# A change to a kernel

A Trainium2 kernel in Tile. Each change is traced through the code before it is run; then its result is given, and at the end why.

## The inputs

From the reference program:

~~~python
D_MODEL = 2048
BATCH = 1
SEQ = 1024
DEPTH = 1
DEC_BATCH = 1
DEC_SEQ = 512
PAST_LEN = 128
N_MEM = 256
DIL_PAIRS = ((128, 1), (512, 4), (2048, 16))
N_DIL = 3
A_HEADS = 4
A_HD = 128
A_WIDTH = A_HEADS * A_HD
B_HEADS = 8
Q_LORA = 512
KV_LORA = 512
D_NOPE = 128
D_ROPE = 64
D_V = 128
B_WIDTH = B_HEADS * D_V
ROPE_BASE = 10000.0
Q_BLOCK = 128
C_HEADS = 4
C_HD = 128
C_WIDTH = C_HEADS * C_HD
D_MIX = A_WIDTH + B_WIDTH + C_WIDTH
N_BUCKETS = 32
MAX_DISTANCE = 1024
EPS = 1e-6
NEG = -1e30
IN_SIZES = (N_DIL * A_WIDTH, A_WIDTH, A_WIDTH, A_WIDTH,
            Q_LORA, KV_LORA, D_ROPE, B_WIDTH,
            C_WIDTH, C_WIDTH)
D_IN = sum(IN_SIZES)
kernel_name = 'hybrid_dilated_mla_memory_encoder'
_drawn_inputs = setup_inputs
def setup_inputs(seed: int = 0) -> dict:
    key = jax.random.key(seed)
    ks = jax.random.split(key, 16)
    def w(k, shape, fan_in):
        return jax.random.normal(k, shape, jnp.float32) * (fan_in ** -0.5)
    def gain(k, dim):
        return 1.0 + 0.01 * jax.random.normal(k, (DEPTH, dim), jnp.float32)
    return {
        'x_prompt': jax.random.normal(ks[0], (BATCH, SEQ, D_MODEL), jnp.float32),
        'x_sample': jax.random.normal(ks[1], (DEC_BATCH, DEC_SEQ, D_MODEL), jnp.float32),
        'mem_prompt': jax.random.normal(ks[2], (BATCH, N_MEM, D_MODEL), jnp.float32),
        'mem_sample': jax.random.normal(ks[3], (DEC_BATCH, N_MEM, D_MODEL), jnp.float32),
        'pre_gain': gain(ks[4], D_MODEL),
        'w_in': w(ks[5], (DEPTH, D_MODEL, D_IN), D_MODEL),
        'q_gain': gain(ks[6], Q_LORA),
        'w_uq': w(ks[7], (DEPTH, Q_LORA, B_HEADS * (D_NOPE + D_ROPE)), Q_LORA),
        'kv_gain': gain(ks[8], KV_LORA),
        'w_ukv': w(ks[9], (DEPTH, KV_LORA, B_HEADS * (D_NOPE + D_V)), KV_LORA),
        'mem_gain': gain(ks[10], D_MODEL),
        'w_mem_kv': w(ks[11], (DEPTH, D_MODEL, 2 * C_WIDTH), D_MODEL),
        'w_out': w(ks[12], (DEPTH, D_MIX, D_MODEL), D_MIX),
        'post_gain': gain(ks[13], D_MODEL),
        'rel_bias': 0.5 * jax.random.normal(ks[14], (N_BUCKETS, N_DIL * A_HEADS), jnp.float32),
    }
def setup_inputs(seed=0):
    import zlib
    import numpy as np
    out = dict(_drawn_inputs(seed))
    spreads = {}
    factors = {'pre_gain': 4.446, 'q_gain': 8.0, 'kv_gain': 8.0, 'mem_gain': 8.0, 'post_gain': 7.833}
    for name, (base, spread) in spreads.items():
        noise = np.random.default_rng([zlib.crc32(name.encode()), seed]).standard_normal(out[name].shape)
        drawn = base * np.exp(spread * noise) if base else spread * noise
        out[name] = __import__('jax').numpy.asarray(drawn.astype(out[name].dtype))
    for name, factor in factors.items():
        out[name] = (out[name] * factor).astype(out[name].dtype)
    return out
~~~

## The kernel

This version passes the check below. Parts that the changes do not touch are left out, as marked.

~~~python
from contextlib import ExitStack
import numpy as np
import concourse.bass as bass
import concourse.tile as tile
from concourse import mybir
from concourse.masks import make_identity
from concourse._compat import with_exitstack
F32 = mybir.dt.float32
F32R = mybir.dt.float32r
AF = mybir.ActivationFunctionType
ALU = mybir.AluOpType
AX = mybir.AxisListType
# ... lines 13 to 16 left out
P = 128
D = 2048
NC_D = D // P
T_P, T_S = 1024, 512
NT = T_P + T_S
N_MEM = 256
EPS = 1e-6
A_SCALE = 128 ** -0.5
# ... lines 25 to 29 left out
REQS = ((0, T_P), (T_P, T_S))
C_AQ, C_AK, C_AV, C_AG = 0, 1536, 2048, 2560
C_CQ, C_CKV, C_KR, C_BG = 3072, 3584, 4096, 4160
C_XQ, C_XG = 5184, 5696
# ... lines 34 to 52 left out
        self.at = {}
    def put(self, step, fn, *args):
        self.at.setdefault(step, []).append((fn, args))
    def run(self, step):
        for fn, args in self.at.pop(step, []):
            fn(*args)
@with_exitstack
def hybrid_layer(ctx: ExitStack, tc: tile.TileContext, x_prompt, x_sample, mem_prompt, mem_sample,
# ... lines 61 to 63 left out
    w_in, w_uq, w_ukv, w_mem_kv, w_out = (w[0] for w in (w_in, w_uq, w_ukv, w_mem_kv, w_out))
    x_rows = lambda t: (x_prompt[0, t:t + P, :] if t < T_P else x_sample[0, t - T_P:t - T_P + P, :])
    y_rows = lambda t: (y_prompt[0, t:t + P, :] if t < T_P else y_sample[0, t - T_P:t - T_P + P, :])
    consts = ctx.enter_context(tc.tile_pool(name="consts", bufs=1))
    dram = ctx.enter_context(tc.tile_pool(name="scratch", bufs=1, space=DRAM))
    def pool(**kw):
        return tc.tile_pool(reuse_waits="tile", **kw)
    def scratch(name, shape):
        return dram.tile(list(shape), F32, name=name)
    qaT = [scratch(f"qaT{i}", (P, NT)) for i in range(12)]
    kaT = [scratch(f"kaT{i}", (P, NT)) for i in range(4)]
    agT = [scratch(f"agT{i}", (P, NT)) for i in range(4)]
    cT = {k: scratch(f"c{k}T", (512, NT)) for k in ("q", "kv")}
    krT = scratch("krT", (64, NT))
    ksT = scratch("ksT", (P, NT))
    bgT = [scratch(f"bgT{i}", (P, NT)) for i in range(8)]
    xqT = [scratch(f"xqT{i}", (2 * P, NT)) for i in range(4)]
    xgT = [scratch(f"xgT{i}", (P, NT)) for i in range(4)]
    va = scratch("va", (NT, 512))
# ... lines 83 to 94 left out
    ident = consts.tile([P, P], F32, name="ident")
# ... lines 96 to 99 left out
    nc.scalar.activation(warm, eps, AF.Copy, scale=2.0)
# ... lines 101 to 104 left out
    def f(ap):
        return ap.bitcast(F32)
    def f32r(ap):
        return ap.bitcast(F32R)
    low = ExitStack()
# ... lines 110 to 113 left out
    with ExitStack() as ph:
# ... lines 115 to 120 left out
        ep = ph.enter_context(pool(name="small", bufs=1))
        LEAD = 4
        steps, before, after = [], Timeline(), Timeline()
        def ring(name, *shape):
            return rp.tile([P] + list(shape), F32, tag="ring", name=name)
        def product_bank():
            return ps_m.tile([P, 512], F32, tag="m", name="m")
        def turn_bank():
            return ps_t.tile([P, 512], F32, tag="t", name="t")
        def stage():
            return sp.tile([P, 512], F32, tag="st", name="st")
        def store_parts(out, st, i):
            H = ep.tile([P, 512], F32R, tag="junk" + "vs"[i % 2], name="H")
# ... lines 134 to 137 left out
        def split_weights(shape, src, scale=1.0, engine=nc.vector):
            H = op.tile([P] + shape, F32R, tag="H", name="wH")
            L = op.tile([P] + shape, F32R, tag="L", name="wL")
            if scale == 1.0:
                nc.scalar.copy(H, src)
                engine.tensor_sub(L, src, f(H))
            else:
                nc.scalar.activation(H, src, AF.Copy, scale=scale)
                nc.vector.scalar_tensor_tensor(L, src, scale, f(H), op0=ALU.mult, op1=ALU.subtract)
            return H, L
# ... lines 148 to 159 left out
        def as_rows(rc, n, rr):
            pt = turn_bank()
            for i in range(n):
                nc.tensor.transpose(pt[:, P * i:P * i + P], rc[:, i:i + 1].to_broadcast([P, P]), ident)
            nc.vector.tensor_copy(rr[:, :P * n], pt[:, :P * n])
            return rr[:, :P * n]
        OPS = ("A11", "A12", "S3", "S2", "A22", "S1", "S4")
# ... lines 167 to 177 left out
        def mem_weights(col, k, c0=0, c1=4):
# ... lines 179 to 188 left out
        def mem_turn(c):
# ... lines 190 to 192 left out
            H, L = (t[:, c % 4, :] for t in mem["h", k])
            pt = turn_bank()
# ... lines 195 to 203 left out
        def mem_rows():
            mem["rr"] = as_rows(mem["rc"], 4, ep.tile([P, 512], F32, tag="sq", name="mrr"))
        def mem_step(col, c):
            def prep():
                engine = nc.gpsimd if MP[0] <= c + col // 32 < MP[1] else nc.vector
                mem["op"].append(split_weights([512], mem["w", col, c // 4][:, c % 4, :], engine=engine))
            def run():
                if c == 0:
                    mem["acc"] = [product_bank() for _ in range(4)]
                wH, wL = mem["op"].pop(0)
                hH, hL = (t[:, c % 4, :] for t in mem["h", c // 4])
                for j, a in enumerate(mem["acc"]):
                    s = slice(P * j, P * j + P)
                    for i, (w, h) in enumerate(((wH, hH), (wH, hL), (wL, hH))):
                        lhsT, rhs = (w[:, s], h) if col == 0 else (h[:, s], w)
                        nc.tensor.matmul(a, lhsT=lhsT, rhs=rhs, start=(c == 0 and i == 0),
                                         stop=(c == NC_D - 1 and i == 2))
# ... lines 221 to 225 left out
                    nc.vector.tensor_mul(st, a, mem["rr"])
                    out = mkT[j][:P], mkT[j][P:]
                else:
                    nc.vector.tensor_scalar(st, a, mem["rc"][:, j:j + 1], None, op0=ALU.mult)
                    out = mv[0, P * j:P * j + P], mv[1, P * j:P * j + P]
                before.put((20, 34)[col > 0] + j, store_parts, out, st, j)
        def load_other_gains():
            gains["pre"] = gain_columns("pre_c", pre_gain, NC_D)
            gains["q"] = gain_columns("q_c", q_gain, 4)
            gains["kv"] = gain_columns("kv_c", kv_gain, 4)
            gains["ones"] = ep.tile([P, 2], F32, name="ones")
# ... lines 237 to 244 left out
            before.put((3, 7, 10, 13)[k], mem_squares, k)
        before.put(2, load_other_gains)
        for c in range(NC_D):
            (after if c > 1 else before).put(c - (2 if c > 1 else LEAD), mem_turn, c)
        before.put(MI, mem_inverse)
        before.put(MI + 2, mem_rows)
        before.put(16, mem_leave, 0)
        before.put(32, mem_leave, 512)
        for col in (0, 512):
            for c in range(NC_D):
# ... lines 255 to 261 stand in the diff
            src = x_prompt[0, t0:t0 + 256] if t0 < T_P else x_sample[0, t0 - T_P:t0 - T_P + 256]
            nc.sync.dma_start(X[b, t, k], src[:, 1024 * k:1024 * k + 1024].rearrange("(i p) d -> p i d", p=P))
        def x_squares(b, t, k, i):
            if (b, t) not in ss:
                ss[b, t] = ep.tile([P, 2, 4], F32, tag="ss", name="ss", bufs=2)
            row_squares(X[b, t, k], [(i, 0, "s"), (i, 1, "v")], lambda i, j: ss[b, t][:, i, 2 * k + j:2 * k + j + 1])
        def x_inverse(b, t):
# ... lines 269 to 275 stand in the diff
                R[b, n] = place(n)
            pt = turn_bank()
            for j in range(2):
                for i in range(2):
                    nc.tensor.transpose(pt[:, P * (2 * j + i):P * (2 * j + i) + P],
                                        X[b, t, k][:, i, P * (c + j):P * (c + j) + P], ident)
            for j in range(2):
                nc.vector.scalar_tensor_tensor(R[b, n][:, c + j, :], pt[:, 256 * j:256 * j + 256],
                                               gains["pre"][:, 8 * k + c + j:8 * k + c + j + 1], rows[b, t],
# ... lines 285 to 293 stand in the diff
        def place_ring(n):
            return ring("h", 8, 256)
        SUMS = {"S3": ("A11", "A21", -1), "S1": ("A21", "A22", 1), "S2": ("A22", "S3", -1), "S4": ("A12", "S2", -1)}
        def half(b, n, i):
            return R[b, n][:, 4 * i:4 * i + 4, :]
        def combine(b, n, place, i, engine):
            x, y, sign = SUMS[n]
            out = half(b, place, i)
            (engine.tensor_add if sign > 0 else engine.tensor_sub)(out, half(b, x, i), half(b, y, i))
            if i:
                R[b, n] = R[b, place]
            elif n == "S3" or n == "S2":
                R[b, n] = R[b, place]
        def split_operand(b, n, i):
            if i == 0:
                A[b, n] = tuple(ap[n].tile([P, 8, 256], F32R, tag=n + x, name=n + x) for x in "HL")
# ... lines 310 to 342 stand in the diff
                T3[i] = ep.tile([P, 4, P], F32, tag="T3", name="T3", bufs=2)
                nc.gpsimd.tensor_sub(T3[i], block(1, 1, i), block(0, 1, i))
            def t1(i):
                nc.gpsimd.tensor_sub(block(0, 0, i), block(0, 1, i), block(0, 0, i))
            def t2(i):
# ... lines 348 to 360 stand in the diff
                    M[j] = product_bank()[:, :256]
                wH, wL = parts.pop((j, i))
                hH, hL = A[b, OPS[j]]
                for c in range(4):
                    for x, (w, h) in enumerate(((wH, hH), (wH, hL), (wL, hH))):
                        nc.tensor.matmul(M[j], lhsT=w[:, c, :], rhs=h[:, 4 * i + c, :], start=(i == c == x == 0),
                                         stop=(i == 1 and c == 3 and x == 2))
            t_1, t_2 = slice(0, 256), slice(256, 512)
            def leave(j):
                add, sub = nc.vector.tensor_add, nc.vector.tensor_sub
                if j == 0:
                    O[1] = dest(1)
                    nc.scalar.copy(O[1][:, t_1], M[0])
                elif j == 1:
                    O[0] = dest(0)
                    add(O[0][:, t_1], O[1][:, t_1], M[1])
                elif j == 3:
                    add(O[1][:, t_1], O[1][:, t_1], M[3])
                    add(O[0][:, t_2], O[1][:, t_1], M[2])
                elif j == 5:
                    add(O[1][:, t_1], O[1][:, t_1], M[5])
                    add(O[1][:, t_2], O[0][:, t_2], M[5])
                    sub(O[0][:, t_2], O[0][:, t_2], M[4])
                    finish(0, O[0])
# ... lines 385 to 405 stand in the diff
                before.put(t0 + 2 * j + 2, leave, j)
        def store(out, b, kind="copy"):
            def finish(n, st):
                c = slice(512 * b, 512 * b + 512)
                if kind == "parts":
                    return store_parts((out[n][:P, c], out[n][P:, c]), st, n)
                if kind == "silu":
                    nc.scalar.activation(st, st, AF.Silu)
                nc.sync.dma_start(out[n][:, c], st)
            return finish
        def store_tokens(b, col):
            got = {}
            def turn(i):
                pt = turn_bank().rearrange("p (q n) -> p q n", n=256)
                for q in range(2):
                    for n in range(2):
                        nc.tensor.transpose(pt[:, q, P * n:P * n + P], got[n][:, P * (2 * i + q):P * (2 * i + q) + P], ident)
                st = stage().rearrange("p (q n) -> p q n", n=256)
                nc.scalar.copy(st, pt)
                t0 = 512 * b + 256 * i
                nc.sync.dma_start(va[t0:t0 + 256, col:col + 256].rearrange("(q p) n -> p q n", p=P), st)
            def finish(n, st):
                got[n] = st
                if n:
                    for i in range(2):
                        before.put(now[0] + 2 + i, turn, i)
            return finish
        now = [0]
        def key_rope(b):
            t0 = len(steps)
            K, parts = {}, {}
            def load():
                K["w"] = ring("rw", NC_D, 64)
                nc.sync.dma_start(K["w"], w_in[:, C_KR:C_KR + 64].rearrange("(c p) n -> p c n", p=P))
            def change():
                nc.vector.tensor_sub(K["w"][:, 8:, :], K["w"][:, 8:, :], K["w"][:, :8, :])
            def prep(j, i):
                W = op.tile([P, 4, P], F32R, tag="H", name="rW")
                c = (0, 8, 8)[j] + 4 * i
                src = K["w"][:, c:c + 4, :]
                nc.scalar.copy(W[:, :, :64], src)
                nc.vector.tensor_sub(W[:, :, 64:], src, f(W[:, :, :64]))
                parts[j, i] = W
            def run(j, i):
                if j == i == 0:
                    K["acc"] = product_bank()
                W = parts.pop((j, i))
                for t, n in (((0, "A11"), (1, "S1")), ((0, "A12"),), ((1, "A22"),))[j]:
                    a = K["acc"][:, 256 * t:256 * t + 256]
                    hH, hL = A[b, n]
                    for c in range(4):
                        first, last = j == t == i == c == 0, (j, i, c) == (1 + t, 1, 3)
                        nc.tensor.matmul(a, lhsT=W[:, c, :], rhs=hH[:, 4 * i + c, :], start=first, stop=last,
                                         skip_group_check=True)
                        nc.tensor.matmul(a[:64], lhsT=W[:, c, :64], rhs=hL[:, 4 * i + c, :], start=False, stop=last,
                                         skip_group_check=True)
            def leave():
                low, st = stage()[:64], stage()[:64]
                nc.scalar.copy(low, K["acc"][64:])
                nc.vector.tensor_add(st, K["acc"][:64], low)
                nc.sync.dma_start(krT[:, 512 * b:512 * b + 512], st)
# ... lines 467 to 472 left out
        CR, SQ = {}, {}
        def low_rank(b, kind, u):
            def dest(n):
                if u == 0 and n == 1:
                    CR[kind] = ring("craw", 4, 512)
                return CR[kind][:, 2 * u + n, :]
            def finish(n, st):
                low_rank_square(kind, st, u == n == 0)
                if u == n == 1:
                    before.put(now[0] + 4, low_rank_sums, kind)
                    before.put(now[0] + 8, low_rank_norm, b, kind)
            return dest, finish
        def low_rank_square(kind, s, first):
            if first:
                SQ[kind] = ep.tile([P, 512], F32, tag="sq", name="sq")
                nc.scalar.activation(SQ[kind], s, AF.Square)
            else:
                s2 = ep.tile([P, 512], F32, tag="junks", name="s2")
                nc.scalar.activation(s2, s, AF.Square)
                nc.vector.tensor_add(SQ[kind], SQ[kind], s2)
        def low_rank_sums(kind):
            pc = turn_bank()
            for t in range(4):
                nc.tensor.matmul(pc[:, 2 * t:2 * t + 2], lhsT=SQ[kind][:, P * t:P * t + P], rhs=gains["ones"], start=True,
                                 stop=True)
            SQ[kind] = ep.tile([P, 4, 2], F32, tag="col", name="col", bufs=2)
            nc.scalar.activation(SQ[kind], pc[:, :8].rearrange("p (a b) -> p a b", b=2), AF.Sqrt, bias=eps, scale=1.0 / 512)
            nc.vector.reciprocal(SQ[kind], SQ[kind])
        def low_rank_norm(b, kind):
            pr = turn_bank()
            for i in range(4):
                nc.tensor.transpose(pr[:, P * i:P * i + P], SQ[kind][:, i, 0:1].to_broadcast([P, P]), ident)
            raw = CR[kind]
            for i in range(4):
# ... lines 507 to 512 stand in the diff
            BT["fl"] = ep.tile([P, P], F32, name="fl")
            BT["rb"], BT["oh"], BT["ub"] = t[:N_B, 0:12], t[:N_B, 16:406], t[:4, 512:512 + U_LEN]
            nc.sync.dma_start(BT["rb"], rel_bias)
            nc.sync.dma_start(BT["oh"], onehot)
            nc.sync.dma_start(BT["fl"], flip)
        def bias_rows(g):
            ub = BT["ub"]
            pu = turn_bank()
            nc.tensor.matmul(pu[:4, :130], lhsT=BT["rb"][:, 4 * g:4 * g + 4], rhs=BT["oh"][:, 130 * g:130 * g + 130],
                             start=True, stop=True)
# ... lines 523 to 525 left out
        def hankel(g, off, parts, w):
            u = u_rows[g]
            return bass.AP(tensor=u.tensor, offset=u.offset + off, ap=[[1, parts], [U_LEN, 4], [1, w]])
        kinds = ((0, P, 256), (1, P, 256), (2, 64, P), (2, 32, P))
        def bias_load(k):
            g, blk, w = kinds[k]
            t = ring("hk", 2, 4, 256)
# ... lines 533 to 541 left out
        def bias_turn(k, h):
# ... lines 543 to 548 left out
        def out_load(cb, c):
# ... lines 550 to 553 left out
            if c % 4 == 0:
                WOT[cb, "t3"] = ring("wo3", 4, 512)
        def out_sums(cb, c, i):
            lo, hi = slice(0, 512), slice(512, 1024)
            t, t3 = WOT[cb, c], WOT[cb, "t3"][:, c % 4, :]
            sub = nc.gpsimd.tensor_sub
            if i == 0:
                sub(t3, t[:, 1, hi], t[:, 0, hi])
            elif i == 1:
                sub(t[:, 0, lo], t[:, 0, hi], t[:, 0, lo])
            elif i == 2:
                sub(t[:, 0, hi], t[:, 1, hi], t[:, 0, lo])
            else:
                sub(t[:, 1, lo], t[:, 1, lo], t[:, 0, hi])
        def out_store(cb, c):
            t = WOT.pop((cb, c))
            for n, src in ((0, t[:, 0, :512]), (1, t[:, 0, 512:]), (3, t[:, 1, :512])):
                nc.sync.dma_start(WO[cb][n][:, 512 * c:512 * c + 512], src)
            if c % 4 == 3:
# ... lines 573 to 580 stand in the diff
                for k in range(2):
                    before.put(load, x_load, b, t, k)
                    for i in range(2):
                        before.put(squares + pace * (2 * k + i) // 4, x_squares, b, t, k, i)
                before.put(inverse, x_inverse, b, t)
                before.put(turn - (2 if kept else 1), x_spread, b, t)
                for k in range(2):
                    for c in range(0, 8, 2):
                        before.put(turn + pace * (8 * k + c) // 8, x_turn, b, t, k, c, place)
                    if kept:
                        before.put(turn + pace * (k + 1), h_store, b, QUARTERS[t][k], QUARTERS[t][k])
        def operands(b, t0, splits):
            for n in splits:
                for i in range(2):
                    before.put(t0 + splits[n] + i, split_operand, b, n, i)
        def sums(b, t0, at, places, pace):
            for n in at:
                for i in range(2):
                    before.put(t0 + at[n] + pace * i, combine, b, n, places[n], i, nc.vector)
        quarters(0, ((8, 10, 12, 15, 2), (10, 13, 15, 18, 2)), place_first, False)
# ... lines 601 to 659 stand in the diff
                now[0] = t
                before.run(t)
                while ready < min(n_steps, t + (2 if t < 20 else LEAD) + 1):
                    steps[ready][0]()
                    ready += 1
                if t >= 0:
                    steps[t][1]()
                after.run(t)
        now[0] = n_steps
        last_leave = lambda rest=before, at=n_steps: rest.run(at)
    with ExitStack() as ph:
# ... lines 671 to 675 left out
        def bank():
            return ps.tile([P, 512], F32, tag="acc", name="acc")
# ... lines 678 to 683 left out
                raw = lp.tile([P, 2, 512], F32, tag="craw", name="craw", bufs=2)
# ... lines 685 to 687 left out
        def split_c(kind, s, engine):
            H, L = halves(cp.tile([P, 2, 4, 512], F32R, tag="c", name="c"))
# ... lines 690 to 694 left out
        W, RAW = {}, {}
# ... lines 696 to 703 left out
        def split_w(key):
            H = lp.tile([P, 4, P], F32R, tag="sH", name="sH", bufs=2)
# ... lines 706 to 709 left out
        def up_block(kind, key, s, out, scale):
            wH, wL = W[key]
            H, L = CN[kind, s]
# ... lines 713 to 724 left out
            def leave():
                if key[0] == "qr":
                    return leave_rotated()
                st = sp.tile([P, 512], F32, tag="st", name="lst", bufs=2)
                if scale is None:
                    nc.vector.tensor_copy(st, a)
                else:
                    nc.vector.tensor_scalar(st, a, scale, None, op0=ALU.mult)
                nc.sync.dma_start(out[:, 512 * s:512 * s + 512], st)
            return leave
        rotated, TB, KR = [], [], {}
        def load_tables():
            for p0 in (0, 512):
                TB.append(tp.tile([P, 2, 512], F32, tag="vL", name="qrt", bufs=2))
# ... lines 739 to 741 left out
            st = sp.tile([P, 512], F32, tag="st", name="qrst", bufs=2)
            nc.vector.tensor_add(st, x[:, 0, :], x[:, 1, :])
            nc.sync.dma_start(out[:, 512 * s:512 * s + 512], st)
        def key_rope_fetch(s):
            x = vp.tile([P, 2, 512], F32, tag="vH", name="krx", bufs=3)
            src = krT[:, 512 * s:512 * s + 512]
# ... lines 748 to 752 left out
        def key_rope(s):
            x = KR.pop(s)
            nc.vector.tensor_mul(x, x, TB[s % 2])
            nc.vector.tensor_add(x[:, 0, :], x[:, 0, :], x[:, 1, :])
            H = f32r(x[:, 1, :])
            nc.scalar.copy(H, x[:, 0, :])
            nc.vector.tensor_sub(x[64:, 0, :], x[64:, 0, :], f(H[64:]))
            nc.scalar.copy(H[64:], x[64:, 0, :])
            nc.sync.dma_start(ksT[:, 512 * s:512 * s + 512], f(H))
# ... lines 762 to 769 left out
        def v_split(g):
            H = vp.tile([P, 4, 256], F32R, tag="vH", name="vH", bufs=3)
# ... lines 772 to 776 left out
        def v_block(g, t):
            wH, wL = W["v", g]
            H, L = CN["kv", t // 4]
# ... lines 780 to 786 left out
            def leave():
                st = sp.tile([P, 2, 256], F32, tag="st", name="lstv", bufs=2)
                nc.vector.tensor_copy(st, a.rearrange("p (a b) -> p a b", a=2))
                nc.sync.dma_start(vb[g][P * t:P * t + 2 * P, :].rearrange("(a p) e -> p a e", p=P), st)
# ... lines 791 to 834 left out
        def dil_plan(r, g):
            T = REQS[r][1]
# ... lines 837 to 855 left out
        QK, PR, ST = {}, {}, {}
# ... lines 857 to 914 left out
        def merge_rows(r, pair):
            T = REQS[r][1]
# ... lines 917 to 919 left out
            rows = qp.tile([P, T_P], F32, tag="rows", name="rows")[:, :T]
# ... lines 921 to 928 left out
        def merge_weights(r, pair):
            T = REQS[r][1]
# ... lines 931 to 991 left out
        OUT, ACC, XP, GT = {}, {}, {}, {}
# ... lines 993 to 1055 left out
        before, after = Timeline(), Timeline()
# ... lines 1057 to 1116 left out
    with ExitStack() as ph:
        kp = ph.enter_context(pool(name="kp", bufs=6))
        parts = {n: ph.enter_context(pool(name=f"parts_{n}", bufs=2 + (n == "v"))) for n in "kvqr"}
        xc = ph.enter_context(pool(name="xc", bufs=2))
        bp = ph.enter_context(pool(name="bp", bufs=2))
        def bank(tag, bufs=1):
# ... lines 1123 to 1141 left out
        def split(r, h, n, engine=nc.gpsimd):
            T = REQS[r][1]
            x = RW.pop((r, h, n))
            H = parts[n].tile([P, T_P], F32R, tag="H", name=n + "H")[:, :T]
            L = parts[n].tile([P, T_P], F32R, tag="L", name=n + "L")[:, :T]
# ... lines 1147 to 1180 left out
        def turn(u, kc):
            pp = bank("pp", 2)
            for qt in range(4):
                nc.tensor.transpose(pp[:, P * qt:P * qt + P], PT[u + (qt,)][:, P * kc:P * kc + P], ident)
            H = bp.tile([P, 512], F32R, tag="pH", name="pH", bufs=4)
            nc.scalar.copy(H, pp)
            return pp, H
# ... lines 1188 to 1191 left out
        O = {}
# ... lines 1193 to 1204 left out
                def leave():
                    c = slice(t0 + 512 * qb, t0 + 512 * qb + 512)
                    y = sp.tile([P, 512], F32, tag="y", name="y")
                    nc.vector.tensor_mul(y, o, GT.pop(u))
                    nc.sync.dma_start(yT[4 + h][:, c], y)
# ... lines 1210 to 1271 left out
        groups = [(r, h, qb) for r in range(2) for h in range(4) for qb in range(REQS[r][1] // 512)]
# ... lines 1273 to 1285 left out
        prep = Timeline()
        AT = ((-4, 1, 3, 5, 7), (-4, 0, 1, 2, 4))
# ... lines 1288 to 1294 left out
        first = 4 * next(i for i, u in enumerate(units) if u[0] == 1)
# ... lines 1296 to 1363 left out
        before, after = Timeline(), Timeline()
        A, RAW, WR, WS, BK, AT_, Z = {}, {}, {}, {}, {}, {}, {}
        S2 = gp.tile([P, 2 * NQ, 4], F32, name="zss")
# ... lines 1367 to 1375 left out
        def y_sum(out, x, y, c, sign=-1, at=None):
# ... lines 1377 to 1379 left out
        def y_split(n, slot, c, engine=nc.vector):
# ... lines 1381 to 1387 left out
            RAW["S2", c] = yp.tile([P, HT], F32, tag="y", name="y")
# ... lines 1389 to 1413 left out
        OPS = ("A11", "A12", "S3", "S1", "S2", "A22", "S4")
# ... lines 1415 to 1418 left out
                BK[q] = ps.tile([P, 512], F32, tag="acc", name="acc")
# ... lines 1420 to 1434 left out
                    Z["row", q] = slots[1].tile([P, 1536], F32, tag=f"s1{q}", name="row")
# ... lines 1436 to 1481 left out
                n, tiles = 1, [slots[1].tile([P, 1536], F32, tag=f"s1{6 + i}", name="row") for i in range(2)]
# ... lines 1483 to 1504 left out
            t = slots[2].tile([P, 3, 512], F32, tag=f"s2{6 + i}", name="rest")
# ... lines 1506 to 1508 left out
        def finish(q, own, split=False):
# ... lines 1510 to 1526 left out
        at = {x: i for i, x in enumerate(order)}
# ... lines 1528 to 1531 left out
        for i, (load, split) in enumerate(((9, 6), (8, 5), (7, 4), (6, 3), (5, 3), (4, 2), (3, 1), (3, 0))):
# ... lines 1533 to 1633 left out
~~~

## The check

Each version is built for the chip and then run in the instruction-level simulator with its race detector on. The run must end, and the outputs must be finite and agree with the reference within bounds. A version can fail by a data race, a semaphore race, a deadlock, NaN or inf, wrong values, a read of memory that it has not written, or a refusal by the build. The simulator fills memory that was never written with NaN and refuses most reads of bytes that still belong to an earlier tile. Tile gives a tile its slot at its first write; tiles of one tag take their slots in the order in which the code first writes them, while other ready work may be reordered; a deadlock over slots is found when the kernel is built.

## Change 1, to the kernel above

~~~diff
--- before.py
+++ after.py
@@ -255,7 +255,7 @@
                 steps.append(mem_step(col, c))
         X, R, A, ss, rc, rows = {}, {}, {}, {}, {}, {}
         QUARTERS = (("A11", "A12"), ("A21", "A22"))
-        hT = {(b, n): scratch(f"h{n}{b}", (P, D)) for b in (1, 2) for n in OPS + ("A21",)}
+        hT = {(b, n): scratch(f"h{n}{b}", (P, D)) for b in (1, 2) for n in ("A11", "A12", "A21", "A22")}
         def x_load(b, t, k):
             X[b, t, k] = ring("x", 2, 1024)
             t0 = 512 * b + 256 * t
@@ -269,7 +269,7 @@
             rc[b, t] = ep.tile([P, 2], F32, tag="rc", name="rc", bufs=2)
             inverse_rms(rc[b, t], ss[b, t])
         def x_spread(b, t):
-            rows[b, t] = as_rows(rc[b, t], 2, stage() if b else ep.tile([P, 512], F32, tag="T3", name="rr", bufs=2))
+            rows[b, t] = as_rows(rc[b, t], 2, stage() if b == 1 else ep.tile([P, 512], F32, tag="T3", name="rr", bufs=2))
         def x_turn(b, t, k, c, place):
             n = QUARTERS[t][k]
             if c == 0:
@@ -285,9 +285,6 @@
                                                op0=ALU.mult, op1=ALU.mult)
         def h_store(b, n, tile):
             nc.sync.dma_start(hT[b, n], R[b, tile].rearrange("p c t -> p (c t)"))
-        def h_load(b, n):
-            R[b, n] = ring("h", 8, 256)
-            nc.sync.dma_start(R[b, n].rearrange("p c t -> p (c t)"), hT[b, n])
         def place_first(n):
             tag = {"A11": "A22H", "A12": "A22L"}.get(n)
             return ap["A22"].tile([P, 8, 256], F32, tag=tag, name="h") if tag else place_ring(n)
@@ -310,33 +307,15 @@
             H, L = (t[:, 4 * i:4 * i + 4, :] for t in A[b, n])
             src = half(b, n, i)
             nc.scalar.copy(H, src)
-            (nc.gpsimd if b and (n, i) in LP else nc.vector).tensor_sub(L, src, f(H))
+            nc.vector.tensor_sub(L, src, f(H))
         SUMS_W = {}
         def pair(b, col, dest, finish, scale=1.0):
             t0 = len(steps)
-            if b == 0:
-                SUMS_W[col] = [scratch(f"w{n}{col}", (P, 8 * w)) for n, w in ((0, 256), (1, 256), (3, P))]
+            SUMS_W[col] = scratch(f"w{col}", (P, 16 * P))
             B, T3, M, O, parts = {}, {}, {}, {}, {}
             def load(k):
                 B[k] = ring("w", 8, 256)
                 nc.sync.dma_start(B[k], w_in[1024 * k:1024 * k + 1024, col:col + 256].rearrange("(c p) n -> p c n", p=P))
-            def store_sums(k):
-                if k < 2:
-                    nc.sync.dma_start(SUMS_W[col][k], B[k].rearrange("p c n -> p (c n)"))
-                else:
-                    for i in range(2):
-                        nc.sync.dma_start(SUMS_W[col][2][:, 512 * i:512 * i + 512], T3[i].rearrange("p c n -> p (c n)"))
-            def load_first():
-                B["first"] = ring("w", 16, P)
-                nc.sync.dma_start(B["first"], w_in[:, col:col + P].rearrange("(c p) n -> p c n", p=P))
-            def load_sums(k):
-                if k < 2:
-                    B[k] = ring("w", 8, 256)
-                    nc.sync.dma_start(B[k].rearrange("p c n -> p (c n)"), SUMS_W[col][k])
-                else:
-                    for i in range(2):
-                        T3[i] = ep.tile([P, 4, P], F32, tag="T3", name="T3", bufs=2)
-                        nc.sync.dma_start(T3[i].rearrange("p c n -> p (c n)"), SUMS_W[col][2][:, 512 * i:512 * i + 512])
             def block(k, n, i):
                 return B[k][:, 4 * i:4 * i + 4, P * n:P * n + P]
             def t3(i):
@@ -348,13 +327,14 @@
                 nc.gpsimd.tensor_sub(block(0, 1, i), block(1, 1, i), block(0, 0, i))
             def t4(i):
                 nc.gpsimd.tensor_sub(block(1, 0, i), block(0, 1, i), block(1, 0, i))
+            def store_t3():
+                for i in range(2):
+                    nc.sync.dma_start(SUMS_W[col][:, 512 * i:512 * i + 512], T3[i].rearrange("p c n -> p (c n)"))
+            def store_t4():
+                nc.sync.dma_start(SUMS_W[col][:, 1024:].rearrange("p (c n) -> p c n", n=P), B[1][:, :, :P])
             def prep(j, i):
-                if b and j < 2:
-                    src = B["first"][:, 8 * j + 4 * i:8 * j + 4 * i + 4, :]
-                elif j == 2:
-                    src = T3[i]
-                else:
-                    src = block(*((0, 0), (1, 0), None, (0, 1), (1, 0), (0, 0), (1, 1))[j], i)
+                src = (block(0, 0, i), block(1, 0, i), T3.get(i), block(0, 1, i), block(1, 0, i), block(0, 0, i),
+                       block(1, 1, i))[j]
                 parts[j, i] = split_weights([4, P], src, scale)
             def run(j, i):
                 if i == 0:
@@ -385,21 +365,15 @@
                 elif j == 6:
                     add(O[1][:, t_1], O[1][:, t_1], M[6])
                     finish(1, O[1])
-            if b == 0:
-                before.put(t0 - 10, load, 0)
-                before.put(t0 - 9, load, 1)
-                for i in range(2):
-                    before.put(t0 - 4 + i, t3, i)
-                    after.put(t0 - 4 + i, t1, i)
-                    after.put(t0 - 3 + i, t2, i)
-                    after.put(t0 - 1 + i, t4, i)
-                for k, at in ((2, 1), (0, 3), (1, 5)):
-                    after.put(t0 + at, store_sums, k)
-            else:
-                before.put(t0 - 12, load_first)
-                before.put(t0 - 9, load_sums, 2)
-                before.put(t0 - 7, load_sums, 0)
-                before.put(t0 - 5, load_sums, 1)
+            before.put(t0 - 10, load, 0)
+            before.put(t0 - 9, load, 1)
+            for i in range(2):
+                before.put(t0 - 4 + i, t3, i)
+                after.put(t0 - 4 + i, t1, i)
+                after.put(t0 - 3 + i, t2, i)
+                after.put(t0 - 1 + i, t4, i)
+            after.put(t0 + 1, store_t3)
+            after.put(t0 + 4, store_t4)
             for j in range(7):
                 for i in range(2):
                     steps.append((lambda j=j, i=i: prep(j, i), lambda j=j, i=i: run(j, i)))
@@ -507,6 +481,194 @@
                 nc.vector.scalar_tensor_tensor(raw[:, i, :], raw[:, i, :], gains[kind][:, i:i + 1], pr, op0=ALU.mult,
                                                op1=ALU.mult)
             nc.sync.dma_start(cT[kind][:, 512 * b:512 * b + 512].rearrange("(c p) t -> p c t", p=P), raw)
+        SLOT = (("A11", "A12"), ("S3", "S2"), ("A22", "S1"))
+        hY = {n: scratch(f"hy{n}", (P, 8 * 512)) for n in ("S1", "S3", "S4")}
+        krp = scratch("krp", (64, 512))
+        PARTS, Y = {}, {}
+        def big_load(n, i):
+            Y[n, i] = t = ring("h", 4, 512)
+            if n in hY:
+                nc.sync.dma_start(t.rearrange("p c t -> p (c t)"), hY[n][:, 2048 * i:2048 * i + 2048])
+                return
+            for u in range(2):
+                src = hT[int(n[1]), QUARTERS[u][int(n[2]) - 1]][:, 1024 * i:1024 * i + 1024]
+                nc.sync.dma_start(t[:, :, 256 * u:256 * u + 256], src.rearrange("p (c t) -> p c t", t=256))
+        def big_sum(n, x, y, place, i, sign=-1):
+            o = Y[place, i]
+            (nc.gpsimd.tensor_add if sign > 0 else nc.gpsimd.tensor_sub)(o, Y[x, i], Y[y, i])
+            Y[n, i] = o
+        def big_store(n, i):
+            nc.sync.dma_start(hY[n][:, 2048 * i:2048 * i + 2048], Y[n, i].rearrange("p c t -> p (c t)"))
+        def big_split(n, slot, i):
+            tag = SLOT[slot][i]
+            A["y", n, i] = H, L = tuple(ap[tag].tile([P, 4, 512], F32R, tag=tag + x, name=n + x) for x in "HL")
+            for c in (slice(0, 2), slice(2, 4)):
+                nc.scalar.copy(H[:, c, :], Y[n, i][:, c, :])
+                nc.vector.tensor_sub(L[:, c, :], Y[n, i][:, c, :], f(H[:, c, :]))
+        def big_part(name):
+            return ep.tile([P, 512], F32, tag="T3", name=name, bufs=2)
+        def big_pair(group, col, dest, finish, scale):
+            t0 = len(steps)
+            js = ((0, 1), (3, 5, 6), (2, 4))[group]
+            B, M, O, parts = {}, {}, {}, {}
+            if group == 0:
+                PARTS[col] = {n: scratch(f"m{n}{col}", (P, 512)) for n in "aUW"}
+            def load():
+                if group == 1:
+                    B["t"], B["b"] = ring("w", 8, 256), ring("w", 8, P)
+                    nc.sync.dma_start(B["t"], w_in[:1024, col:col + 256].rearrange("(c p) n -> p c n", p=P))
+                    nc.sync.dma_start(B["b"], w_in[1024:, col + P:col + 256].rearrange("(c p) n -> p c n", p=P))
+                    return
+                B["w"] = ring("w", 16, P)
+                nc.sync.dma_start(B["w"], SUMS_W[col].rearrange("p (c n) -> p c n", n=P) if group else
+                                  w_in[:, col:col + P].rearrange("(c p) n -> p c n", p=P))
+            def sum_1():
+                nc.gpsimd.tensor_sub(B["t"][:, :, :P], B["t"][:, :, P:], B["t"][:, :, :P])
+            def sum_2():
+                nc.gpsimd.tensor_sub(B["t"][:, :, P:], B["b"], B["t"][:, :, :P])
+            def prep(j, i):
+                c = slice(4 * i, 4 * i + 4)
+                if group == 1:
+                    src = B["t"][:, c, P:] if j == 3 else B["t"][:, c, :P] if j == 5 else B["b"][:, c, :]
+                else:
+                    k = 8 * js.index(j) + 4 * i
+                    src = B["w"][:, k:k + 4, :]
+                parts[j, i] = split_weights([4, P], src, scale)
+            def run(j, i):
+                if i == 0:
+                    M[j] = product_bank()
+                wH, wL = parts.pop((j, i))
+                hH, hL = A["y", OPS[j], i]
+                for c in range(4):
+                    for x, (w, h) in enumerate(((wH, hH), (wH, hL), (wL, hH))):
+                        nc.tensor.matmul(M[j], lhsT=w[:, c, :], rhs=h[:, c, :], start=(i == c == x == 0),
+                                         stop=(i == 1 and c == 3 and x == 2))
+            def part_load(n):
+                O[n] = stage() if n == "U" else big_part(n)
+                nc.sync.dma_start(O[n], PARTS[col][n])
+            def part_store(n):
+                nc.sync.dma_start(PARTS[col][n], O[n])
+            def out(b, n, other):
+                return dest(b, n) if dest and dest(b, n) is not None else other() if callable(other) else other
+            def leave(j):
+                add = nc.vector.tensor_add
+                if j == 0:
+                    O["a"] = stage()
+                    nc.scalar.copy(O["a"], M[0])
+                    part_store("a")
+                elif j == 1:
+                    st = out(1, 0, stage)
+                    add(st, O["a"], M[1])
+                    finish(1, 0, st)
+                elif j == 3:
+                    O["U"] = stage()
+                    add(O["U"], O["a"], M[3])
+                    part_store("U")
+                elif j == 5:
+                    O["W"] = stage()
+                    add(O["W"], O["U"], M[5])
+                    part_store("W")
+                elif j == 6:
+                    st = out(1, 1, O["a"])
+                    add(st, O["W"], M[6])
+                    finish(1, 1, st)
+                elif j == 2:
+                    st = out(2, 1, O["W"])
+                    add(st, O["W"], M[2])
+                    add(O["U"], O["U"], M[2])
+                    finish(2, 1, st)
+                else:
+                    st = out(2, 0, O["U"])
+                    nc.vector.tensor_sub(st, O["U"], M[4])
+                    finish(2, 0, st)
+            before.put(t0 - (8, 9, 8)[group], load)
+            if group == 1:
+                before.put(t0 - 6, sum_1)
+                before.put(t0 - 5, sum_2)
+                before.put(t0 - 2, part_load, "a")
+            elif group == 2:
+                before.put(t0 - 2, part_load, "W")
+                before.put(t0 - 1, part_load, "U")
+            for k, j in enumerate(js):
+                for i in range(2):
+                    steps.append((lambda j=j, i=i: prep(j, i), lambda j=j, i=i: run(j, i)))
+                before.put(t0 + 2 * k + 2, leave, j)
+        def big_tokens(col):
+            def turn(b, n, st):
+                pt = turn_bank()
+                for q in range(4):
+                    nc.tensor.transpose(pt[:, P * q:P * q + P], st[:, P * q:P * q + P], ident)
+                rows = stage()
+                nc.scalar.copy(rows, pt)
+                c = col + P * n
+                nc.sync.dma_start(va[512 * b:512 * b + 512, c:c + P].rearrange("(q p) n -> p q n", p=P),
+                                  rows.rearrange("p (q n) -> p q n", n=P))
+            def finish(b, n, st):
+                before.put(now[0] + 1, turn, b, n, st)
+            return None, finish
+        def big_low_rank(kind, u):
+            row = lambda n: slice(P * (2 * u + n), P * (2 * u + n) + P)
+            def dest(b, n):
+                if (b, n) == (1, 0):
+                    return None
+                if u == 0 and n == 1 and ("y", kind, b) not in CR:
+                    CR["y", kind, b] = CR[kind] = ap["S4"].tile([P, 4, 512], F32, tag="S4" + ("H" if kind == "q" else "L"),
+                                                               name="craw")
+                    if b == 1:
+                        for k in (0, 2):
+                            nc.sync.dma_start(CR[kind][:, k, :], cT[kind][P * k:P * k + P, 512:1024])
+                return CR[kind][:, 2 * u + n, :]
+            def finish(b, n, st):
+                if (b, n) == (1, 0):
+                    nc.sync.dma_start(cT[kind][row(0), 512:1024], st)
+                elif u == 1 and n == (b == 1):
+                    for i in range(4):
+                        before.put(now[0] + 1 + i // 2, low_rank_square, kind, CR[kind][:, i, :], i == 0)
+                    before.put(now[0] + 5, low_rank_sums, kind)
+                    before.put(now[0] + 8, low_rank_norm, b, kind)
+            return dest, finish
+        def big_key_rope(group):
+            t0 = len(steps)
+            K, parts = {}, {}
+            js = ((0, "A11"), (1, "A12")), ((0, "S1"),), ((2, "A22"),)
+            def load():
+                K["w"] = ring("rw", NC_D, 64)
+                nc.sync.dma_start(K["w"], w_in[:, C_KR:C_KR + 64].rearrange("(c p) n -> p c n", p=P))
+            def change():
+                nc.vector.tensor_sub(K["w"][:, 8:, :], K["w"][:, 8:, :], K["w"][:, :8, :])
+            def prep(j, i):
+                W = op.tile([P, 4, P], F32R, tag="H", name="rW")
+                c = (0, 8, 8)[j] + 4 * i
+                src = K["w"][:, c:c + 4, :]
+                nc.scalar.copy(W[:, :, :64], src)
+                nc.vector.tensor_sub(W[:, :, 64:], src, f(W[:, :, :64]))
+                parts[j, i] = W
+            def run(j, n, i):
+                first, last = (j, n, i) == js[group][0] + (0,), (j, n, i) == js[group][-1] + (1,)
+                if first:
+                    K["acc"] = product_bank()
+                W = parts.pop((j, i))
+                hH, hL = A["y", n, i]
+                for c in range(4):
+                    nc.tensor.matmul(K["acc"], lhsT=W[:, c, :], rhs=hH[:, c, :], start=first and c == 0,
+                                     stop=last and c == 3, skip_group_check=True)
+                    nc.tensor.matmul(K["acc"][:64], lhsT=W[:, c, :64], rhs=hL[:, c, :], start=False,
+                                     stop=last and c == 3, skip_group_check=True)
+            def leave():
+                low, st = stage()[:64], stage()[:64]
+                nc.scalar.copy(low, K["acc"][64:])
+                nc.vector.tensor_add(st, K["acc"][:64], low)
+                if group == 2:
+                    nc.sync.dma_start(low, krp)
+                    nc.vector.tensor_add(st, st, low)
+                nc.sync.dma_start(krp if group == 1 else krT[:, 512 * (1 + group // 2):512 * (2 + group // 2)], st)
+            before.put(t0 - 10, load)
+            if group == 2:
+                before.put(t0 - 6, change)
+            for j, n in js[group]:
+                for i in range(2):
+                    steps.append((lambda j=j, i=i: prep(j, i), lambda j=j, n=n, i=i: run(j, n, i)))
+            before.put(len(steps) + 1, leave)
         BT = {}
         def bias_fetch():
             t = ring("brow", D)
@@ -573,8 +735,6 @@
                 nc.sync.dma_start(WO[cb][2][:, 512 * c - 1536:512 * c + 512], WOT[cb, "t3"].rearrange("p c n -> p (c n)"))
         WOT = {}
         AT={"A11": 2, "A12": 4, "S3": 6, "S2": 8, "A22": 13, "S1": 15, "S4": 17}
-        LP=(("A12",1),("S3",1),("S2",1),("A22",1),("S1",1))
-        AL={"A11": -5, "A12": -3, "S3": 0, "S2": 2, "A22": 8, "S1": 9, "S4": 11}
         def quarters(b, at, place, kept):
             for t in range(2):
                 load, squares, inverse, turn, pace = at[t]
@@ -601,59 +761,74 @@
         sums(0, 0, {"S3": 22, "S1": 24, "S2": 25, "S4": 27}, {"S3": "A11", "S1": "A21", "S2": "A11", "S4": "A12"},
              1)
         operands(0, 0, {"A11": 19, "A12": 20, "S3": 23, "S2": 26, "S1": 28, "S4": 32, "A22": 35})
-        for b in range(3):
-            start = len(steps)
-            plain = lambda n: stage()
-            for u in range(2):
-                pair(b, C_CQ + 256 * u, *low_rank(b, "q", u))
-                if u == 0:
-                    key_rope(b)
-            for u in range(2):
-                pair(b, C_CKV + 256 * u, *low_rank(b, "kv", u))
-            for u in range(6):
-                pair(b, C_AQ + 256 * u, plain, store(qaT[2 * u:2 * u + 2], b), -A_SCALE)
-            for u in range(2):
-                pair(b, C_XQ + 256 * u, plain, store(xqT[2 * u:2 * u + 2], b, "parts"), A_SCALE)
-            for u in range(2):
-                pair(b, C_AV + 256 * u, plain, store_tokens(b, 256 * u))
-            for u in range(2):
-                pair(b, C_AG + 256 * u, plain, store(agT[2 * u:2 * u + 2], b, "silu"))
-            for u in range(4):
-                pair(b, C_BG + 256 * u, plain, store(bgT[2 * u:2 * u + 2], b, "silu"))
-            for u in range(2):
-                pair(b, C_XG + 256 * u, plain, store(xgT[2 * u:2 * u + 2], b, "silu"))
-            for u in range(2):
-                pair(b, C_AK + 256 * u, plain, store(kaT[2 * u:2 * u + 2], b))
-            end = len(steps)
-            if b == 0:
-                s = start + 6 + 14 * 5
-                before.put(s, bias_fetch)
-                for g in range(3):
-                    before.put(s + 7 + 2 * g, bias_rows, g)
-                for k in range(4):
-                    before.put(s + 14 + 14 * k, bias_load, k)
-                    for h in range(4):
-                        before.put(s + 20 + 14 * k + h, bias_turn, k, h)
-            if b == 2:
-                for i in range(16):
-                    s = start + 20 + 18 * i
-                    before.put(s, out_load, i // 8, i % 8)
-                    for k in range(4):
-                        before.put(s + 7 + 2 * k, out_sums, i // 8, i % 8, k)
-                    before.put(s + 15, out_store, i // 8, i % 8)
-            if b < 2:
-                quarters(b + 1, [(s, s + 5, s + 9, s + 14, 4) for s in (end - 9 * 14, end - 6 * 14)], place_ring, True)
-                s = end - 56
-                HL, HC, HS, pace = ((6,7,8,20),(12,16,20,26),(16,20,24,30),2)
-                for n, at in zip(("A11", "A21", "A22", "A12"), HL):
-                    before.put(s + at, h_load, b + 1, n)
-                places = {"S3": "A11", "S1": "A21", "S2": "A22", "S4": "A12"}
-                sums(b + 1, s, dict(zip(places, HC)), places, pace)
-                for n, at in zip(places, HS):
-                    before.put(s + at, h_store, b + 1, n, places[n])
-                for n, at in AL.items():
-                    before.put(end - 14 + at, h_load, b + 1, n)
-                operands(b + 1, end - 14, AT)
+        plain = lambda n: stage()
+        start = len(steps)
+        for u in range(2):
+            pair(0, C_CQ + 256 * u, *low_rank(0, "q", u))
+            if u == 0:
+                key_rope(0)
+        for u in range(2):
+            pair(0, C_CKV + 256 * u, *low_rank(0, "kv", u))
+        rest = []
+        for c, n, scale, out, kind in ((C_AQ, 6, -A_SCALE, qaT, "copy"), (C_XQ, 2, A_SCALE, xqT, "parts"), (C_AV, 2, 1.0, None, ""),
+                                       (C_AG, 2, 1.0, agT, "silu"), (C_BG, 4, 1.0, bgT, "silu"), (C_XG, 2, 1.0, xgT, "silu"),
+                                       (C_AK, 2, 1.0, kaT, "copy")):
+            for u in range(n):
+                col = c + 256 * u
+                if out is None:
+                    pair(0, col, plain, store_tokens(0, 256 * u), scale)
+                    rest.append((col, *big_tokens(256 * u), scale))
+                else:
+                    ends = [store(out[2 * u:2 * u + 2], b, kind) for b in range(3)]
+                    pair(0, col, plain, ends[0], scale)
+                    rest.append((col, None, lambda b, n, st, ends=ends: ends[b](n, st), scale))
+        end = len(steps)
+        s = start + 6 + 14 * 5
+        before.put(s, bias_fetch)
+        for g in range(3):
+            before.put(s + 7 + 2 * g, bias_rows, g)
+        for k in range(4):
+            before.put(s + 14 + 14 * k, bias_load, k)
+            for h in range(4):
+                before.put(s + 20 + 14 * k + h, bias_turn, k, h)
+        quarters(1, [(s, s + 5, s + 9, s + 14, 6) for s in (end - 10 * 14, end - 6 * 14)], place_ring, True)
+        for n, slot, i, load, split in (("A11", 0, 0, 17, 11), ("A11", 0, 1, 15, 8), ("A12", 1, 0, 12, 5), ("A12", 1, 1, 10, 2)):
+            before.put(end - load, big_load, n, i)
+            before.put(end - split, big_split, n, slot, i)
+        groups = []
+        for g in range(3):
+            groups.append(len(steps))
+            for k, u in enumerate((0, 1, 0, 1)):
+                kind = ("q", "kv")[k // 2]
+                big_pair(g, (C_CQ, C_CKV)[k // 2] + 256 * u, *big_low_rank(kind, u), 1.0)
+                if k == 0:
+                    big_key_rope(g)
+            for a in rest:
+                big_pair(g, *a)
+        g0, g1, g2 = groups
+        quarters(2, [(s, s + 4, s + 7, s + 10, 8) for s in (g0 + 6, g0 + 28)], place_ring, True)
+        for i in range(2):
+            s = g0 + 54 + 16 * i
+            for n in ("A11", "A21", "A22", "A12"):
+                before.put(s + 3 * (n == "A12"), big_load, n, i)
+            before.put(s + 3, big_sum, "S3", "A11", "A21", "A11", i)
+            before.put(s + 4, big_store, "S3", i)
+            before.put(s + 5, big_sum, "S1", "A21", "A22", "A21", i, 1)
+            before.put(s + 6, big_store, "S1", i)
+            before.put(s + 7, big_sum, "S2", "A22", "S3", "A22", i)
+            before.put(s + 9, big_sum, "S4", "A12", "S2", "A12", i)
+            before.put(s + 10, big_split, "S2", 2, i)
+            before.put(s + 11, big_store, "S4", i)
+        for g, n, slot, i, load, split in ((g1, "S1", 0, 0, 10, 3), (g1, "S1", 0, 1, 9, 2), (g1, "S4", 1, 0, 7, 1), (g1, "S4", 1, 1, 5, -1),
+                                           (g2, "S3", 2, 0, 11, 5), (g2, "S3", 2, 1, 10, 4), (g2, "A22", 0, 0, 8, 2), (g2, "A22", 0, 1, 6, 0)):
+            before.put(g - load, big_load, n, i)
+            before.put(g - split, big_split, n, slot, i)
+        for i in range(16):
+            s = g1 + 8 + 8 * i
+            before.put(s, out_load, i // 8, i % 8)
+            for k in range(4):
+                before.put(s + 3 + k, out_sums, i // 8, i % 8, k)
+            before.put(s + 7, out_store, i // 8, i % 8)
         n_steps, ready = len(steps), 0
         with tc.manual_schedule(engines=IN_ORDER):
             for t in range(-LEAD, n_steps):
~~~

### Trace

**Step 1. The diff, hunk by hunk.**
- `hT`: keys reduced to four names, for b in 1, 2; DRAM (128, 2048) each.
- `x_spread`: b = 1 takes `stage()`, b = 0 and 2 take tag `T3`.
- `h_load`, `LP` and `AL` removed; `split_operand` always uses vector.
- `pair`: `SUMS_W[col]` becomes one (128, 2048) DRAM scratch; `store_t3`, `store_t4` replace the sum stores; the `b > 0` loads go.
- New `SLOT`, `hY`, `krp`, `big_*`: 512-token operands in `ap[tag]`, partial products in DRAM `PARTS`, `craw` under tags `S4H`/`S4L`.
- Driver: one pass for b = 0, then three groups of big pairs; `quarters(1, ...)` with pace 6, `quarters(2, ...)` with pace 8; output weight sums moved to group 1.

**Step 2. Are the operand names consistent?** `big_load("A11", i)` reads `hT[1, "A11"]` for u = 0 and `hT[1, "A21"]` for u = 1; the first digit is the 512-token block, the second the K half. `"A12"` gives b = 1, `QUARTERS[u][1]`, that is A12 and A22. `"A22"` gives `hT[2, ...]`. The slice `1024*i` wide 1024 is 4 chunks of 256, landing in `t[:, :, 256*u:...]` of [128, 4, 512]. The four keys stored by `h_store(b, QUARTERS[t][k])` are exactly the keys kept. Shapes and names agree.

**Step 3. Do the splits overwrite slots still read by the last b = 0 pair?** That pair has steps end-14 to end-1. A11 is read at end-14, end-13; A12 at end-12, end-11; S3 at end-10, end-9; S2 at end-8, end-7. The new splits: tag A11 at end-11, A12 at end-8, S3 at end-5, S2 at end-2. Each is traced after the last matmul on its tag. A tile is 4·512·4 = 8192 bytes, as 8·256·4 was. `big_split("S2", 2, i)` at g0+64 and g0+80 takes A22 and S1, last read before end. Closed.

**Step 4. Group lengths.** `rest` has 6+2+2+2+4+2+2 = 20 entries. Group 0: 24·4 + 4 = 100 steps, so g1 = g0+100. Group 1: 24·6 + 2 = 146. Group 2: 24·4 + 2 = 98. The group 0 matmuls read `A["y", "A11"|"A12", i]`; group 1 S2, S1, S4 through `OPS[3], OPS[5], OPS[6]`; group 2 S3 and A22 through `OPS[2], OPS[4]`. All five later operands have a split before use: for g2, S3 at g2-5 and g2-4, A22 at g2-2 and g2. The A22 matmuls of the first pair stand at g2+2 and g2+3.

**Step 5. `quarters(1)` timing.** The tuple is (s, s+5, s+9, s+14, 6). Squares are put at `squares + pace * (2 * k + i) // 4`: offsets 0, 6//4 = 1, 12//4 = 3, 18//4 = 4, so s+5, s+6, s+8, s+9. `x_inverse` is put at s+9, after the squares in the same list, and `Timeline.run` goes through that list in put order. So the last square precedes the inverse by position only, but it does precede it. Turns of k = 0 run at s+14, 15, 17, 18 and its store at s+20. Sound.

**Step 6. `quarters(2)` timing.** The tuple is (s, s+4, s+7, s+10, 8), s = g0+6 and g0+28. Offsets with pace 8: 0, 8//4 = 2, 16//4 = 4, 24//4 = 6.
- (k, i) = (0, 0): s+4, writes `ss[2,t][:, 0, 0:2]`.
- (0, 1): s+6, writes `[:, 1, 0:2]`.
- (1, 0): s+8, writes `[:, 0, 2:4]`.
- (1, 1): s+10, writes `[:, 1, 2:4]`.
- `before.put(inverse, x_inverse, b, t)`: s+7.

Does anything write columns 2 and 3 before s+7? The only writer printed is `row_squares(X[b, t, k], ..., lambda i, j: ss[b, t][:, i, 2 * k + j:...])`. The tile comes from `ep.tile([P, 2, 4], ..., tag="ss", bufs=2)` with no memset. For t = 0, s = g0+6: tile made at g0+10, inverse at g0+13, k = 1 squares at g0+14 and g0+16. So `inverse_rms(rc[b, t], ss[b, t])` is handed the whole tile with 4 of its 8 columns unwritten. Its body is left out, but a row's mean square over 2048 elements needs all four partial sums of 512.

**Step 7. Could scheduling rescue the order?** The loop runs `before.run(t)` step by step, so the read is traced before the two later writes. The dependency Tile derives is then write-after-read: the k = 1 squares follow the inverse. No reordering makes the read see them.

**Step 8. What do the bytes hold?** Tag `ss` has two slots, already used by `ss[0,0]`, `ss[0,1]`, `ss[1,0]`, `ss[1,1]`. The first write at g0+10 gives `ss[2,0]` a slot whose other columns still belong to `ss[1,0]`. Reading these is a read of bytes belonging to an earlier tile, which the simulator refuses. Before wrong scales or NaN can be compared, the run stops there.

**Step 9. Anything earlier, at the build?** `rows[1, t]` holds a `stage()` tile from s+12 to s+25, longer than with pace 4 (s+12 to s+21); the buffer count of `sp` is left out, so a slot cycle can be neither shown nor excluded. The ring's buffer count is left out too. Engine legality: `big_sum` on gpsimd reads and writes SBUF; `leave` reads PSUM on vector or scalar only; each `M[j]` is one bank of 512 fp32.

**Step 10. Remaining places.** `SUMS_W[col]` gets T3 in columns 0 to 1023 and block (1,0) after `t4` (t0-1, t0) at t0+4; group 2 reads k = 0 and 8 chunks in that order. `CR` for b = 1 reloads rows 0 and 2 from `cT`, which `finish(1, 0)` stored in group 0, and `dest` writes 1 and 3. `hT[2]` stores end at g0+54, put before the g0+54 loads. `krp` is written in group 1 and read in group 2.

**Step 11. Weighing.** The inverse in `quarters(2)` before its k = 1 squares is fixed by the trace on every schedule. A slot deadlock at the build is only possible, on unseen counts. Forecast: the run should stop at the read of `ss[2, 0]` columns that its tile has not written.

Verdict before the run: it reads memory that it has not written, or goes out of bounds (chance of passing: 3 in 100).

### Result

The version read memory that it had not written, or went out of bounds.

~~~text
RuntimeError: Attempt to read data for sbuf tensor ss_8231 (id: 1098) accessed memory that's potentially conflicting with
  - ss_5339 (line 266, id: 708)
~~~

## Trying a fix

Step 6 found this fault. The message's `ss_8231` is likely `ss[2, 0]`, read by the inverse at g0+13 before the k = 1 squares at g0+14 and g0+16; `ss_5339`, made on line 266, is the earlier tile of step 8. A repair has to put all four squares ahead of the inverse, for both quarters, without moving the turns and stores.

~~~diff
--- before.py
+++ after.py
@@ -742,5 +742,5 @@
                     before.put(load, x_load, b, t, k)
                     for i in range(2):
-                        before.put(squares + pace * (2 * k + i) // 4, x_squares, b, t, k, i)
+                        before.put(squares + min(pace, 6) * (2 * k + i) // 4, x_squares, b, t, k, i)
                 before.put(inverse, x_inverse, b, t)
                 before.put(turn - (2 if kept else 1), x_spread, b, t)
@@ -807,5 +807,5 @@
                 big_pair(g, *a)
         g0, g1, g2 = groups
-        quarters(2, [(s, s + 4, s + 7, s + 10, 8) for s in (g0 + 6, g0 + 28)], place_ring, True)
+        quarters(2, [(s, s + 4, s + 8, s + 10, 8) for s in (g0 + 6, g0 + 28)], place_ring, True)
         for i in range(2):
             s = g0 + 54 + 16 * i
~~~

The squares now stand at s+4, s+5, s+7 and s+8, with the inverse at s+8 and the spread at turn-2 = s+8, put in that order in one list. Paces 2 and 6 keep their offsets, and loads, turns and stores stay, so the last store still precedes the loads at g0+54. The failed run got past the build, and only squares and inverse move by one or two steps. The risk is a fault in the later groups that the stop hid. Chance of passing: 80 in 100.

The patched version passed the check.

The pass confirms the order: all four squares now precede the inverse, and the cure is real on a chip too, though the patched version was not run on one. The cap and the `s + 8` were not tested apart, but by the printed offsets neither is enough alone: the cap alone leaves the last square at s+8 behind an inverse at s+7, and `s + 8` alone leaves it at s+10. Given up is spacing between squares. "without moving the turns and stores" is too strict: as far as order goes, they may move as long as the spread stays behind the inverse, the turns follow the spread and each store stays ahead of its reload; stores that move past `g0 + 54` need that base moved too. No other printed place needs mending.

## Why change 1 failed

The deciding rule comes from the check: the simulator refuses most reads of bytes that still belong to an earlier tile, and `bufs=2` makes this fifth `ss` tile reuse a slot. Before the change, paces 2 and 4 put the last square one step ahead of the inverse. A chip would be harmed: the read is ordered before the writes, so the scales for block 2 would use stale sums (not run).

The trace in hindsight. The forecast was right. Step 6 decided it, and its figures recount. Step 8 named the refusal that came, though the pair with `ss[1, 0]` stays likely. One false figure, in step 9: "from s+12 to s+25". The last turn is at s + 14 + 6·14//8 = s+24; the pace 4 figure, s+21, is right. Step 6 rested partly on the left-out `inverse_rms`, and step 9 left a slot cycle open on left-out buffer counts. The run reached the simulator, so the build found no cycle in the failing version; the patched version keeps `quarters(1, ...)` at pace 6 and passed.

To carry over. When a schedule's pace is raised while its stage offsets are fixed by hand, compute the last producer's step, here squares + 3·pace//4, against the consumer's step, and likewise the last store against the first reload.
